# Layer stack of three attention kinds with pooling, convolution and recurrence

A Trainium2 kernel in raw Bass, and a series of changes to it. Each change is traced through the code, then its result is given.

The kernel streams weight pieces of SUB columns into four slots of RAW; the scalar engine copies each into WH, the vector engine writes the remainder into WL, and the tensor engine multiplies both parts into alternating halves of GP. Three attentions (DSA, SWA, MOBA) run between these multiplications: each of these three engines calls its tick functions after a piece, and a unit's scores, softmax, transposes and value products fall on fixed ticks. Score rows pass through LOG, transposes through PT and outputs through OP, while the gpsimd engine loads bias rows from DRAM. All order between engines comes from semaphores written by hand: `hi_ready`, `lo_ready` and `subs_used` guard the weight slots, `psum_free` and `lo_taken` the GP halves, and pairs such as `log_ready` and `log_free` guard the attention buffers. The vector engine writes the final tiles and the sync engine sends them out in the five groups of LAST.

## The inputs

The reference program's inputs, by name, type and shape:

~~~text
x: float32 [1, 256, 2048]
rel_bias: float32 [32, 32]
even_norm: float32 [1, 2048]
even_w_in: float32 [1, 2048, 5328]
even_pool_w: float32 [1, 4, 256, 256]
even_pool_scale: float32 [1, 1024]
even_q_gain: float32 [1, 64]
even_k_gain: float32 [1, 64]
even_w_out: float32 [1, 2048, 2048]
odd_norm: float32 [1, 2048]
odd_w_in: float32 [1, 2048, 4608]
odd_q_gain: float32 [1, 64]
odd_k_gain: float32 [1, 64]
odd_sinks: float32 [1, 32]
odd_w_out: float32 [1, 2048, 2048]
norm_mix_g_2: float32 [1, 2048]
w_in_2: float32 [1, 2048, 14336]
gate_b_2: float32 [1, 6144]
rel_table_2: float32 [32, 8]
w_attn_o_2: float32 [1, 1024, 2048]
lru_conv_w_2: float32 [1, 4, 1024]
lru_conv_b_2: float32 [1, 1024]
lru_wa_2: float32 [1, 8, 128, 128]
lru_ba_2: float32 [1, 1024]
lru_wx_2: float32 [1, 8, 128, 128]
lru_bx_2: float32 [1, 1024]
lru_lambda_2: float32 [1, 1024]
w_lru_o_2: float32 [1, 1024, 2048]
sc_conv_w_2: float32 [1, 3, 1024]
w_sc_o_2: float32 [1, 1024, 2048]
w_out_2: float32 [1, 2048, 2048]
norm_mlp_g_2: float32 [1, 2048]
w_mlp_up_2: float32 [1, 2048, 8192]
w_mlp_down_2: float32 [1, 8192, 2048]
final_g_2: float32 [2048]
~~~

## The kernel

This version passes the check below. Parts that the changes do not touch are left out, as marked.

~~~python
import math
from contextlib import ExitStack, contextmanager
import numpy as np
import concourse.bass as bass
from concourse import mybir
F32 = mybir.dt.float32
F32R = mybir.dt.float32r
ALU = mybir.AluOpType
ACT = mybir.ActivationFunctionType
AX_X = mybir.AxisListType.X
P = 128
T = 256
D = 2048
NT = D // P
HALF = NT // 2
UNIT = HALF * T
EPS = 1e-6
NEG = -1.0e30
SUB = 1024
AHEAD = 4
BLK = 4 * P
DSA_HEADS, SWA_HEADS, MOBA_HEADS = 16, 32, 8
HD = 64
MHD = 128
TOPK = 64
TAKEN = -3.0e38
FUTURE = -1.0e38
ROWS = 384
LN1P_TERMS = 11
POOL_WINDOWS = (2, 4, 8, 16)
# ... lines 31 to 34 left out
MIX_BLOCKS = L3_BLOCKS + 48
OUT_BLOCKS = MIX_BLOCKS + 8
# ... lines 37 to 46 left out
LAST = ((0, 4), (4, 4), (8, 4), (12, 2), (14, 2))
WARM = 24
SMALL = {}
N_SMALL = 0
# ... lines 51 to 57 left out
    def __init__(self, sem):
        self.sem, self.base, self.i, self.step = sem, 0, None, 0
    @property
    def value(self):
        return self.base if self.i is None else self.i * self.step + self.base
    def add(self, n=1):
        self.base += n
        return self.value
# ... lines 66 to 81 left out
    def banks(self, u):
        return [[0, 2], [1, 3]]
    def packs(self, u):
        blocks = [(h, kt) for h in range(4) for kt in range(self.units[u][1] + 1)]
        return [blocks[k:k + 4] for k in range(0, len(blocks), 4)]
    def n_banks(self, u):
        return sum(len(self.banks(v)) for v in range(u))
    def n_packs(self, u):
        return sum(len(self.packs(v)) for v in range(u))
    def n_flushes(self, u):
        return sum(last for *_, last in self.units[:u])
    def due(self, tick):
        return [(u, tick - at, (tick - at - 6 - self.units[u][1]) if self.units[u][2] else None)
                for u, at in enumerate(self.at) if 0 <= tick - at <= 13]
    def gate_at(self, u):
        return {(SWA_HEADS, 5): 4, (SWA_HEADS, 9): 5}.get((self.heads, u), 3)
    def high_at(self, u):
        last = u == len(self.units) - 1
        return self.gate_at(u) + (0 if last or (self.heads, u) in ((SWA_HEADS, 5), (SWA_HEADS, 9)) else 1)
def index_banks(qt):
    n = 4 // (qt + 1)
    return [[h0 + 2 * m + odd for m in range(n)] for h0 in range(0, DSA_HEADS, 2 * n) for odd in range(2)]
DSA = Attention(DSA_HEADS, HD, 0, [L1_ATTEND + 2 + n for n in (0, 4, 7, 10, 14, 18, 21, 24)])
SWA = Attention(SWA_HEADS, HD, DSA_HEADS,
                [start + n for start in L2_START for n in ((0, 4, 7, 10) if start < L2_START[3] else (0, 3, 6, 9))])
MOBA = Attention(MOBA_HEADS, MHD, DSA_HEADS + SWA_HEADS, [5, 12, 19, 26])
FLUSHED = (1, 2, 3, 6) + tuple(range(7, 19))
BEFORE = {}
# ... lines 110 to 114 left out
def build(nc, x_in, w_in, small_in_dram, tables_in, onehot_in, const_in, out):
    n_subs = w_in.shape[0]
    bias_rows = nc.dram_tensor("bias_rows", [DSA_HEADS + SWA_HEADS + MOBA_HEADS, ROWS], F32, kind="Internal")
# ... lines 118 to 123 left out
    def view(name, shape, offset, dt=F32):
        return nc.alloc_sbuf_tensor_at(name, shape, dt, offset=offset)
    with ExitStack() as ctx:
        def sem(name):
            return ctx.enter_context(nc.semaphore(name))
        X = fixed("X", [P, NT, T])
        RAW = fixed("RAW", [P, AHEAD, SUB])
        WH = fixed("WH", [P, AHEAD, SUB], F32R)
        WL = fixed("WL", [P, AHEAD, SUB], F32R)
        H2 = fixed("H2", [P, NT, 2, T], F32R)
        HH, HL = H2[:, :, 0, :], H2[:, :, 1, :]
        g_at = place[0]
        G2 = fixed("G2", [P, NT, 2, T], F32R)
        GH, GL = G2[:, :, 0, :], G2[:, :, 1, :]
        s_at = place[0]
        S = fixed("S", [P, 8 * HALF, T])
# ... lines 140 to 144 left out
        SQACC = fixed("SQACC", [P, 2, T])
        LO = fixed("LO", [P, 2, T])
        pts_at = place[0]
        pts = fixed("pts", [P, 2, 512])
        TF = fixed("TF", [P, 512])
# ... lines 150 to 159 left out
        def unit(k):
            return s_at + 4 * UNIT * k
        def gunit(k):
            return g_at + 4 * UNIT * k
        def col(name, k=0, n=1):
            a = SMALL[name] + k
            return small[:, a:a + n]
        TABS = view("TABS", [33, 96], unit(7) + 4 * 3 * ROWS)
        SQTMP = view("SQTMP", [P, 2, T], pts_at)
        ONEHOT = view("ONEHOT", [33, 3, ROWS], unit(6))
        ROWS_SB = view("ROWS_SB", [32, 3, ROWS], unit(7))
        EA, EB, KT1, IKT = S[:, 40, :], S[:, 41, :], S[:, 42, :], S[:, 43, :]
        V1 = view("V1", [P, 2, P], unit(5) + 16 * T)
        IW = view("IW", [P, 2, P], unit(5) + 20 * T)
        SCORE = view("SCORE", [P, 384], unit(5) + 24 * T)
        TOP8 = view("TOP8", [P, 2, 8], unit(5) + 30 * T)
        INV = view("INV", [P, 4, 16], unit(5) + 30 * T + 64)
        RELU = view("RELU", [P, 2, 512], gunit(0))
# ... lines 178 to 180 left out
        WINDOW = [view(f"WINDOW{k}", [P, HALF, T], gunit(k)) for k in range(2)]
# ... lines 182 to 190 left out
        SCH, SCL = SC2[:, :, 0, :], SC2[:, :, 1, :]
        XC2 = view("XC2", [P, HALF, 2, T], gunit(2), F32R)
        XCH, XCL = XC2[:, :, 0, :], XC2[:, :, 1, :]
        LRU_I = view("LRU_I", [P, HALF, T], gunit(2))
        LRU_A = view("LRU_A", [P, HALF, T], gunit(3))
        LRU_A2 = view("LRU_A2", [P, HALF, T], pts_at)
        LRU_M = S[:, 24:32, :]
        XC = S[:, 56:64, :]
        SP8 = view("SP8", [P, 8, HALF], rq_at)
        MIX = S[:, 0:16, :]
        SG = S[:, 16:18, :]
        MT = S[:, 20:22, :]
        YT = S[:, 22:24, :]
        UT = S[:, 0:2, :]
        UU = S[:, 4:6, :]
        LAST_SQ = S[:, 8:12, :]
        LBUF = {a: view(f"L{n}", [P, 2, 4, T], o) for n, (a, o) in
                enumerate(((DSA, unit(7)), (SWA, unit(5)), (MOBA, gunit(2))))}
        BBUF = {a: view(f"B{n}", [P, 2, 4, T], o) for n, (a, o) in
                enumerate(((DSA, unit(6)), (SWA, unit(6)), (MOBA, unit(7))))}
        GP = ctx.enter_context(nc.psum_tensor("GP", [P, 2, 4, T], F32))
        LOG = ctx.enter_context(nc.psum_tensor("LOG", [P, 2, 512], F32))
        PT = ctx.enter_context(nc.psum_tensor("PT", [P, 4, P], F32))
        OP = ctx.enter_context(nc.psum_tensor("OP", [P, 512], F32))
        def gate_sums(gate, n):
            if gate == 0:
                return LOG[:, n // 2, (n % 2) * T:(n % 2 + 1) * T]
            return OP[:, (n % 2) * T:(n % 2 + 1) * T] if n >= 2 else PT[:, 2 * n:2 * n + 2, :].rearrange("p b q -> p (b q)")
        def halves_of(block):
            return GP[:, block % 2].rearrange("p (n h) t -> p n h t", h=2)
        raw_full = [sem(f"raw_full{k}") for k in range(AHEAD)]
        hi_ready, lo_ready, subs_used = sem("hi_ready"), sem("lo_ready"), sem("subs_used")
        psum_free, lo_taken = sem("psum_free"), sem("lo_taken")
        consts_in = sem("consts_in")
        gain_in, small_in, sq0_ready = sem("gain_in"), sem("small_in"), sem("sq0_ready")
        x_in_sem = [sem(f"x_in{k}") for k in range(4)]
        hh_ready, hl_ready = sem("hh_ready"), sem("hl_ready")
        gh_ready, gl_ready = sem("gh_ready"), sem("gl_ready")
        sq_ready, ssq_done = sem("sq_ready"), sem("ssq_done")
        var_ready, std_ready = sem("var_ready"), sem("std_ready")
        gate_ready = sem("gate_ready")
# ... lines 232 to 256 left out
        def _(sp):
            for k in range(AHEAD):
                sp.dma_start(X[:, 4 * k:4 * k + 4, :], x_in[:, 4 * k:4 * k + 4, :]).then_inc(x_in_sem[k], 16)
                sp.dma_start(RAW[:, k, :], w_in[k]).then_inc(raw_full[k], 16)
            with sp.Fori(1, n_subs // AHEAD) as i:
                for k in range(AHEAD):
                    sp.wait_ge(lo_ready, AHEAD * i + (k + 1 - AHEAD))
                    sp.dma_start(RAW[:, k, :], w_in[AHEAD * i + k]).then_inc(raw_full[k], 16)
            for n, (t, k) in enumerate(LAST):
                sp.wait_ge(out_ready, n + 1)
                sp.dma_start(out[:, t:t + k, :], S[:, 16 + t:16 + t + k, :]).then_inc(out_done, 16)
            sp.wait_ge(out_done, 16 * len(LAST))
        @block.tensor
        def _(pe):
# ... lines 271 to 276 left out
            def take_high():
                pe.wait_ge(hi_ready, sub.value + 1)
                return sub.base % AHEAD
            def by_halves(o, w, r, start, stop):
                for m in range(2):
                    c = slice(HD * m, HD * m + HD)
                    mm = pe.matmul(o[c], w[:, c], r, start=start, stop=stop, skip_group_check=True)
                return mm
            def take_sub():
                pe.wait_ge(lo_ready, sub.value + 1)
                return sub.base % AHEAD
            def open_block():
                if blk.base >= 2:
                    pe.wait_ge(psum_free, blk.value - 1)
                blk.add()
                return blk.base - 1
            def gemm(R2, nkt=NT, k0=0, ready=None, tiles=None, tick=None):
                ps = halves_of(open_block())
                for j in range(nkt // 4):
                    if ready is not None:
                        done, before, step = ready
                        pe.wait_ge(done, before + step * (j + 1))
                    slot = take_high()
                    wh = WH[:, slot].rearrange("p (k n) -> p k n", k=4)
                    wl = WL[:, slot].rearrange("p (k n) -> p k n", k=4)
                    for k in range(4):
                        if tiles is not None:
                            pe.wait_ge(hl_ready, tiles + 4 * j + k + 1)
                        for n in range(2):
                            pe.matmul(ps[:, n], wh[:, k, n * P:(n + 1) * P], R2[:, k0 + 4 * j + k],
                                      start=(j == 0 and k == 0), stop=False, skip_group_check=True)
                    take_sub()
                    for k in range(4):
                        for n in range(2):
                            mm = pe.matmul(ps[:, n, 1, :], wl[:, k, n * P:(n + 1) * P], R2[:, k0 + 4 * j + k, 0, :],
                                           start=False, stop=(4 * j + k == nkt - 1), skip_group_check=True)
                    mm.then_inc(subs_used, 1)
                    sub.add()
                    if tick:
                        tick(j)
            def gemm_pair(R2, tiles, waits, tick):
                halves, n = [], 0
                for b, pairs in ((0, range(6)), (1, range(6)), (0, (6, 7)), (1, (6, 7))):
                    if pairs[0] == 0:
                        halves.append(GP[:, open_block() % 2])
                    for j in pairs:
# ... lines 323 to 327 left out
                        for k in range(2):
                            kt = tiles[2 * j + k]
                            for m in range(4):
                                c = slice(m * P, (m + 1) * P)
                                mm = three(halves[b][:, m], wh[:, k, c], wl[:, k, c], R2[:, kt],
                                           start=(j == 0 and k == 0 and m % 2 == 0), stop=(j == 7 and k == 1))
                        mm.then_inc(subs_used, 1)
                        sub.add()
                        tick(n)
                        n += 1
            def gemms(n, R2):
                with loop(pe, n, [(sub, 4 * AHEAD), (blk, 4)]):
                    for _ in range(4):
                        gemm(R2)
            def ssq(n):
                pe.wait_ge(sq_ready, n + 1)
                pe.matmul(OP[:, 0:T], ones[:, :], SQACC[:, 0, :], start=True, stop=False)
                pe.matmul(OP[:, 0:T], ones[:, :], SQACC[:, 1, :], start=False, stop=True)\
                  .then_inc(ssq_done, 1)
            def transposes(src, wait, done, free):
                pe.wait_ge(*wait)
                if pt_free[0]:
                    pe.wait_ge(*pt_free[0])
                for b, ap in enumerate(src):
                    mm = pe.transpose(PT[:, b, :], ap, ident[:, :])
                mm.then_inc(done, 1)
                pt_free[0] = free
            def attend(a, tick, q_of, k_of, v_of):
                u0, bank0, pk0, f0 = BEFORE[a]
                L = LBUF[a]
                for u, d, flush in reversed(a.due(tick)):
                    chunk, qt, _ = a.units[u]
                    nk, packs = P * (qt + 1), a.packs(u)
                    bank, pk, fl = bank0 + a.n_banks(u), pk0 + a.n_packs(u), f0 + a.n_flushes(u)
                    if d == 0:
                        if bank >= 2:
                            pe.wait_ge(log_free, bank)
                        turns = [(m, b) for m in range(2) for b in range(2)]
                        for m, b in turns if a.hd == HD else sorted(turns, key=lambda t: t[1]):
                            h = a.banks(u)[b][m]
                            mm = pe.matmul(LOG[:, (bank + b) % 2, m * nk:(m + 1) * nk],
                                           q_of(4 * chunk + h, qt), k_of(4 * chunk + h, nk),
                                           start=True, stop=True, skip_group_check=True)
                            if m == 1:
                                mm.then_inc(log_ready, 1)
                    if d - 5 in range(len(packs)):
                        k = d - 5
                        transposes([L[:, u % 2, h, kt * P:(kt + 1) * P] for h, kt in packs[k]],
                                   (p_ready, u0 + u + 1), pt_ready, (pt_taken, pk + k + 1))
                    if d - 6 in range(len(packs)):
                        k = d - 6
                        pe.wait_ge(pt_taken, pk + k + 1)
                        if k == 0 and chunk % a.per == 0 and fl:
                            pe.wait_ge(o_ready, fl)
                        for b, (h, kt) in enumerate(packs[k]):
                            c = (4 * (chunk % a.per) + h) * a.hd
                            mm = by_halves(OP[:, c:c + a.hd], pts[:, (pk + k) % 2, b * P:(b + 1) * P],
                                           v_of(4 * chunk + h, kt), start=(c == 0 and kt == 0), stop=(kt == qt))
                        mm.then_inc(pv_done, 1)
                    if flush == 2:
                        transposes([o_sb[:, b * P:(b + 1) * P] for b in range(4)],
                                   (o_ready, fl + 1), ot_ready, (ot_taken, fl + 1))
            def bias_tables():
                pe.wait_ge(consts_in, 16 * 4)
                pe.wait_ge(psum_free, 1)
                for k, o in enumerate((LOG[0:32, 0, 0:ROWS], LOG[32:64, 1, 0:ROWS], OP[64:96, 0:ROWS])):
                    mm = pe.matmul(o, TABS[0:33, 32 * k:32 * k + 32], ONEHOT[0:33, k, :], start=True, stop=True)
                mm.then_inc(rows_done, 1)
            pe.wait_ge(consts_set, 1)
            for _ in range(WARM):
                pe.matmul(OP[:, 0:P], ones[:, :], ones[:, :], start=True, stop=True)
            gemm(H2, tiles=0)
            def half_rows(tile_of):
                return lambda h, qt: S[HD * (h % 2):HD * (h % 2) + HD, tile_of(h), qt * P:(qt + 1) * P]
            def index(n):
                if n == 0:
                    pe.wait_ge(psum_free, 5)
                if n >= 2:
                    pe.wait_ge(idx_free, n)
                qt, even = [(qt, heads) for qt in (1, 0) for heads in index_banks(qt)][n]
                nk = P * (qt + 1)
                for m, h0 in enumerate(even):
                    for b in range(2):
                        h, r = h0 + b, slice(HD * b, HD * b + HD)
                        mm = pe.matmul(LOG[:, b, m * nk:(m + 1) * nk],
                                       S[r, h // 2, qt * P:(qt + 1) * P], IKT[r, 0:nk],
                                       start=True, stop=True, skip_group_check=True)
                        if m == len(even) - 1:
                            mm.then_inc(idx_ready, 1)
            def tick1(n):
                if n == 0:
                    ssq(0)
                if n == 4:
                    bias_tables()
                if n == 5:
                    transposes([(EA, EB)[b // 2][:, (b % 2) * P:(b % 2 + 1) * P] for b in range(4)],
                               (psum_free, 1), once["va_transposed"], (once["va_taken"], 1))
                if n == 7:
                    pe.wait_ge(once["ksq1"], 1)
                    pe.wait_ge(rows_copied, 1)
                    pe.matmul(LOG[:, 0, 0:T], ones[0:HD, :], KSQ1[0:HD, :], start=True, stop=True)\
                      .then_inc(once["ksq1_summed"], 1)
                if n - L1_INDEX - 1 in range(0, 12, 2):
                    index(n - L1_INDEX - 1)
                if n == L1_QUERIES + 2:
                    pe.wait_ge(once["q1_squared"], 1)
                    pe.wait_ge(idx_free, 12)
                    for qt in range(2):
                        for t in range(HALF):
                            c = DSA_HEADS * qt + 2 * t
                            mm = by_halves(LOG[:, 1, c:c + 2], SQ1[:, t, qt * P:(qt + 1) * P], pair[:, :],
                                           start=True, stop=True)
                    mm.then_inc(once["q1_summed"], 1)
                if n == DSA.at[0]:
                    pe.wait_ge(once["dsa_operands"], 1)
                attend(DSA, n, half_rows(lambda h: HALF + h // 2),
                       lambda h, nk: KT1[HD * (h % 2):HD * (h % 2) + HD, 0:nk],
                       lambda h, kt: V1[:, kt, HD:2 * HD])
            for b in range(20):
                gemm(H2, tick=lambda j: tick1(4 * b + j))
            for half in range(2):
# ... lines 449 to 453 left out
                for g in range(2):
                    for k in range(2):
                        for n in range(2):
                            c = slice(n * P, (n + 1) * P)
                            kt = 4 * half + 2 * g + k
                            mm = three(ps[:, 2 * g + n], wh[:, g, k, c], wl[:, g, k, c], G2[:, kt],
                                       start=(k == 0 and n == 0), stop=(k == 1))
                mm.then_inc(subs_used, 1)
                sub.add()
                tick1(L1_POOL + half)
# ... lines 464 to 468 left out
            def tick2(n):
# ... lines 470 to 472 left out
                if n == 4:
                    pe.wait_ge(once["ksq2"], 1)
                    pe.wait_ge(log_free, BEFORE[SWA][1])
                    for a in range(2):
                        r = slice(HD * a, HD * a + HD)
                        mm = pe.matmul(LOG[r, 0, :].rearrange("p (a t) -> p a t", a=2), ones[r, 0:HD],
                                       KSQ2[r, :, :], start=True, stop=True, skip_group_check=True)
                    mm.then_inc(once["ksq2_summed"], 1)
                if n in L2_START:
                    pe.wait_ge(kv_head_ready, L2_START.index(n) + 1)
# ... lines 483 to 485 left out
                if n in L2_SUMS:
# ... lines 487 to 489 left out
                    for qt in range(2):
                        for t in range(4):
                            c = 8 * qt + 2 * t
                            mm = by_halves(PT[:, 0, c:c + 2], SQ2[:, t, qt * P:(qt + 1) * P], pair[:, :],
                                           start=True, stop=True)
                    mm.then_inc(q2_summed, 1)
                    pt_free[0] = (q2_taken, j + 1)
            for b in range(16):
# ... lines 498 to 513 left out
            def lru_gates(half):
                if half == 0:
                    pe.wait_ge(once["xc_lo"], 1)
                    pe.wait_ge(log_free, BEFORE[MOBA][1] + MOBA.n_banks(4))
                    pe.wait_ge(*pt_free[0])
                else:
# ... lines 520 to 556 left out
            for k in range(6):
# ... lines 558 to 560 left out
                mm = pe.matmul(OP[:, 0:T], ones[:, :], src, start=(k == 0), stop=(k == 5))
            mm.then_inc(ssq_done, 1)
        @block.scalar
        def _(act):
# ... lines 565 to 568 left out
            def splits(n, tick=None):
                for j in range(n):
                    slot = sub.base % AHEAD
                    act.wait_ge(raw_full[slot], raw[slot].add(16))
                    if sub.i is not None or sub.base >= AHEAD:
                        act.wait_ge(subs_used, sub.value - (AHEAD - 1))
                    act.activation(WH[:, slot], RAW[:, slot], ACT.Copy).then_inc(hi_ready, 1)
                    sub.add()
                    if tick:
                        tick(j)
            def block_splits(tick=None, subs=4):
                splits(subs, tick)
                leave_low(subs)
            def leave_low(subs):
                act.wait_ge(subs_used, used.add(subs))
                if blk.base:
                    act.wait_ge(psum_free, blk.value)
                blk.add()
                act.activation(LO[:, :, :], halves_of(blk.base - 1)[:, :, 1, :], ACT.Copy).then_inc(lo_taken, 1)
            def wide_splits(n, tick=None):
                splits(n, tick)
                used.add(n)
                blk.add()
            def root(src, dst):
                act.wait_ge(var_ready, var.add())
                act.activation(dst, src, ACT.Sqrt).then_inc(std_ready, 1)
            def token_root():
                root(TF[:, 0:T], TF[:, T:])
            def h_hi(gain, t0, n, ready):
                act.wait_ge(*ready)
                for k in range(n):
                    act.activation(HH[:, bass.ds(t0 + k, 1), :], X[:, bass.ds(t0 + k, 1), :], ACT.Copy,
                                   scale=small[:, bass.ds(t0 + (SMALL[gain] + k), 1)]).then_inc(hh_ready, 1)
            def paired_residual_blocks(gain, tick):
                wide_splits(14, tick)
# ... lines 604 to 624 left out
            def attend(a, tick):
                u0, _, pk0, f0 = BEFORE[a]
                L = LBUF[a]
                due = [(u, d, flush, a.units[u][0], a.units[u][1], f0 + a.n_flushes(u))
                       for u, d, flush in a.due(tick)]
                for u, d, flush, chunk, qt, fl in due:
# ... lines 631 to 637 left out
                    if flush == 2:
                        act.wait_ge(ot_ready, fl + 1)
                        if fl:
                            act.wait_ge(gl_ready, FLUSHED[fl - 1])
                        act.activation(TF[:, :].rearrange("p (b q) -> p b q", b=4), PT[:, :, :],
                                       ACT.Copy).then_inc(ot_taken, 1)
                for u, d, flush, chunk, qt, fl in due:
                    if d == 3:
# ... lines 646 to 655 left out
                for u, d, flush, chunk, qt, fl in due:
                    if flush == a.high_at(u):
                        t0 = 4 * (a.n_flushes(u) // 2) + (HALF if a is DSA else 0)
                        act.wait_ge(ot_taken if a is MOBA else gated, fl + 1)
                        act.activation(GH[:, t0:t0 + 4, qt * P:(qt + 1) * P],
                                       TF[:, :].rearrange("p (b q) -> p b q", b=4), ACT.Copy).then_inc(gh_ready, 1)
            act.dma_start(small[:, 0:NT], small_in_dram[:, 0:NT]).then_inc(gain_in, 16)
            act.wait_ge(consts_set, 1)
            act.activation(gg[:, 0:1], ones[:, 0:1], ACT.Copy).then_inc(act_step, 1)
            act.dma_start(TABS[:, :], tables_in).then_inc(consts_in, 16)
            act.dma_start(ONEHOT[:, :, :], onehot_in).then_inc(consts_in, 16)
            act.dma_start(ident[:, :], const_in[:, 0:P]).then_inc(consts_in, 16)
            act.dma_start(INV[:, :, :], const_in[:, P:P + 64].rearrange("p (g t) -> p g t", g=4))\
               .then_inc(consts_in, 16)
            act.dma_start(small[:, NT:], small_in_dram[:, NT:]).then_inc(small_in, 16)
            act.wait_ge(gain_in, 16)
            for n in range(4):
                h_hi("g_even", 4 * n, 4, (x_in_sem[n], 16))
                splits(1)
            for n in range(4):
                act.activation(S[:, 16 + 4 * n:20 + 4 * n, :], X[:, 4 * n:4 * n + 4, :], ACT.Square)\
                   .then_inc(sq0_ready, 1)
                if n % 2:
                    splits(1)
# ... lines 680 to 682 left out
            def tick1(n):
                if n == 4:
                    act.wait_ge(psum_free, 1)
                    act.activation(KSQ1[0:HD, :], EA[0:HD, :], ACT.Square).then_inc(once["ksq1"], 1)
                if n == 8:
                    root(TF[:, 0:T], TF[:, T:])
                if n - L1_INDEX - 1 in range(12):
                    k = n - L1_INDEX - 1
                    act.wait_ge(idx_ready, k + 1)
                    if k >= 2:
                        act.wait_ge(relu_used, k - 1)
                    act.activation(RELU[:, k % 2, :], LOG[:, k % 2, :], ACT.Relu).then_inc(idx_free, 1)
                if n == L1_QUERIES:
                    act.wait_ge(psum_free, 9)
                    act.activation(SQ1[:, :, :], S[:, HALF:2 * HALF, :], ACT.Square).then_inc(once["q1_squared"], 1)
                if n == L1_QUERIES + 4:
                    root(TF[:, 0:32], TF[:, T:T + 32])
                attend(DSA, n)
                if n in L1_SILU:
                    half = L1_SILU.index(n)
                    act.wait_ge(psum_free, 15 + 2 * half)
                    g = S[:, 16 + 4 * half:20 + 4 * half, :]
                    act.activation(g, g, ACT.Silu).then_inc(silu1, 1)
                if n == L1_POOL - 5:
                    act.wait_ge(once["pooled"], 1)
                    act.activation(GH[:, 0:8, :], S[:, 0:8, :], ACT.Copy).then_inc(once["pooled_hi"], 1)
                if n in (L1_POOL - 8, L1_POOL):
                    half = n // L1_POOL
                    act.wait_ge(psum_free, L1_PROJ - 2 + 2 * half)
                    g = S[:, 32 + 4 * half:36 + 4 * half, :]
                    act.activation(g, g, ACT.Silu).then_inc(once["silu_pool"], 1)
            for b in range(20):
                block_splits(lambda j: tick1(4 * b + j))
            for half in range(2):
                wide_splits(1, lambda j: tick1(L1_POOL + half))
                act.wait_ge(psum_free, blk.value)
                act.activation(GH[:, 4 * half:4 * half + 4, :], S[:, 24 + 4 * half:28 + 4 * half, :], ACT.Copy)\
                   .then_inc(gh_ready, 1)
# ... lines 721 to 751 left out
            with loop(act, 2, rounds):
                for _ in range(4):
                    block_splits()
            def lru_sigmoids(gate, half):
                dst, b = ((LRU_M, "ba"), (LRU_I, "bx"))[gate]
                for n in range(4):
# ... lines 758 to 862 left out
        def _(dve):
# ... lines 864 to 868 left out
            def splits(n, tick=None):
                for j in range(n):
                    slot = sub.base % AHEAD
                    dve.wait_ge(hi_ready, sub.value + 1)
                    dve.tensor_tensor(WL[:, slot], RAW[:, slot], WH[:, slot].bitcast(F32), ALU.subtract)\
                       .then_inc(lo_ready, 1)
                    sub.add()
                    if tick:
                        tick(j)
            def step(ins):
                ins.then_inc(dve_step, 1)
                dve.wait_ge(dve_step, steps_n.add())
# ... lines 881 to 884 left out
            def whole(dst, n=4):
                used.add(n)
                dve.wait_ge(lo_taken, lo.add())
                blk.add()
                return dve.tensor_tensor(dst, halves_of(blk.base - 1)[:, :, 0, :], LO[:, :, :], ALU.add)
            def rs_of(n):
                return rs[:, None, :].to_broadcast([P, n, T])
            def times_rs(dst):
                step(whole(dst))
                dve.tensor_tensor(dst, dst, rs_of(2), ALU.mult).then_inc(psum_free, 1)
            def variance(src, n, var, ready):
                dve.wait_ge(*ready)
                return dve.tensor_scalar(var, src, 1.0 / n, EPS, ALU.mult, ALU.add).then_inc(var_ready, 1)
# ... lines 898 to 904 left out
            def rsqrt(src, n, var, tmp, y, ready):
                variance(src, n, var, ready)
                rsqrt_of(var, tmp, y)
            def token_norm(n):
                rsqrt(OP[:, 0:T], D, TF[:, 0:T], TF[:, T:], rs[:, :], (ssq_done, n + 1))
            def h_lo(gain, t0, n):
                for k in range(n):
                    s = bass.ds(t0 + k, 1)
                    dve.wait_ge(hh_ready, hh.add())
                    dve.scalar_tensor_tensor(out=HL[:, s, :], in0=X[:, s, :],
                                             scalar=small[:, bass.ds(t0 + (SMALL[gain] + k), 1)],
                                             in1=HH[:, s, :].bitcast(F32), op0=ALU.mult, op1=ALU.subtract)\
                       .then_inc(hl_ready, 1)
            def g_lo(dst, src, hi):
                dve.wait_ge(gh_ready, gh.add())
                dve.tensor_tensor(dst, src, hi.bitcast(F32), ALU.subtract).then_inc(gl_ready, 1)
# ... lines 921 to 926 left out
            def add_residual(t0):
                block_done(4)
                ps, s = halves_of(blk.base - 1), bass.ds(t0, 2)
                step(dve.tensor_tensor(X[:, s, :], ps[:, :, 0, :], X[:, s, :], ALU.add))
                dve.tensor_tensor(X[:, s, :], ps[:, :, 1, :], X[:, s, :], ALU.add).then_inc(psum_free, 1)
# ... lines 932 to 956 left out
            def attend(a, tick, scale, gate=None, mask=None):
                u0, bank0, pk0, f0 = BEFORE[a]
                L, B = LBUF[a], BBUF[a]
# ... lines 960 to 967 left out
                for u, d, flush, chunk, qt, fl in due:
                    if flush == 0:
# ... lines 970 to 976 left out
                        if fl:
                            dve.wait_ge(ot_ready, fl)
                        dve.tensor_tensor(o_sb[:, :].rearrange("p (h d) -> p h d", h=n),
                                          OP[:, :].rearrange("p (h d) -> p h d", h=n),
                                          r_sums[:, 0:n, None].to_broadcast([P, n, a.hd]), ALU.mult)\
                           .then_inc(o_ready, 1)
                for u, d, flush, chunk, qt, fl in due:
                    if gate is not None and flush == a.gate_at(u):
                        g = a.n_flushes(u) // 2
                        dve.wait_ge(gate, g + 1)
                        dve.wait_ge(ot_taken, fl + 1)
                        dve.tensor_tensor(tf, tf, S[:, 16 + 4 * g:20 + 4 * g, qt * P:(qt + 1) * P], ALU.mult)\
                           .then_inc(gated, 1)
                for u, d, flush, chunk, qt, fl in due:
                    if d == 1:
                        bank = bank0 + a.n_banks(u)
                        nk, gc = P * (qt + 1), a.row0 // 4 + chunk
                        if qt:
                            dve.wait_ge(bias_in[gc % 2], 16 * (gc // 2 + 1))
                        if u >= 2:
                            dve.wait_ge(pt_ready, pk0 + a.n_packs(u - 1))
                        for heads in a.banks(u):
                            dve.wait_ge(log_ready, bank + 1)
                            for m, h in enumerate(heads):
                                ins = dve.scalar_tensor_tensor(
                                    out=L[:, u % 2, h, 0:nk], in0=LOG[:, bank % 2, m * nk:(m + 1) * nk],
                                    scalar=scale(4 * chunk + h, qt), in1=B[:, gc % 2, h, nk - 1::-1],
                                    op0=ALU.mult, op1=ALU.add)
                            ins.then_inc(log_free, 1)
                            bank += 1
                        dve.wait_ge(log_free, bank)
                        if mask is not None:
                            step(dve.tensor_tensor(L[:, u % 2, :, 0:nk], L[:, u % 2, :, 0:nk],
# ... lines 1010 to 1013 left out
                            step(ins)
                            sink = col("sinks", 4 * chunk, 4)
                            step(dve.scalar_tensor_tensor(out=nm, in0=sink, scalar=-1.0, in1=nm,
                                                          op0=ALU.mult, op1=ALU.min))
                            ins = dve.tensor_tensor(sink_d[:, u % 4, :], sink, nm, ALU.add)
                        ins.then_inc(max_ready, 1)
            for n in range(4):
                h_lo("g_even", 4 * n, 4)
                splits(1)
            for k in (16, 24):
                dve.wait_ge(sq0_ready, 2 * (k // 8) - 2)
                step(dve.tensor_tensor(S[:, k:k + 4, :], S[:, k:k + 4, :], S[:, k + 4:k + 8, :], ALU.add))
                if k == 16:
                    splits(1)
            step(dve.tensor_tensor(S[:, 16:20, :], S[:, 16:20, :], S[:, 24:28, :], ALU.add))
            dve.tensor_tensor(SQACC[:, :, :], S[:, 16:18, :], S[:, 18:20, :], ALU.add).then_inc(sq_ready, 1)
            splits(1)
            dve.wait_ge(small_in, 16)
            dve.tensor_tensor(gg[:, 0:1], col("dsa_q"), col("dsa_k"), ALU.mult)
            step(dve.tensor_tensor(gg[:, 1:2], col("swa_q"), col("swa_k"), ALU.mult))
            splits(2)
            token_norm(0)
            step(whole(S[:, 40:42, :]))
            step(dve.tensor_tensor(S[:, 40:42, :], S[:, 40:42, :], rs_of(2), ALU.mult))
            for a in range(2):
                ins = dve.tensor_copy(IKT[HD * a:HD * a + HD, :], EB[0:HD, :])
            ins.then_inc(psum_free, 1)
            def scores(n):
                qt, heads = [(qt, heads) for qt in (1, 0) for heads in index_banks(qt)][n]
                nk, at = P * (qt + 1), 0 if qt else T
                score = SCORE[:, at:at + nk]
                dve.wait_ge(idx_free, n + 1)
                for m, h in enumerate(heads):
                    w = IW[:, qt, HD + h:HD + h + 1]
                    relu = RELU[:, n % 2, m * nk:(m + 1) * nk]
                    if h == 0:
                        step(dve.tensor_scalar(score, relu, w, None, ALU.mult))
                    else:
                        step(dve.scalar_tensor_tensor(out=score, in0=relu, scalar=w, in1=score,
                                                      op0=ALU.mult, op1=ALU.add))
                dve.sem_inc(relu_used, 1)
            def tick1(n):
                if n == 5:
                    dve.wait_ge(rows_done, 1)
                    dve.tensor_copy(ROWS_SB[:, 0, :], LOG[0:32, 0, 0:ROWS])
                    dve.tensor_copy(ROWS_SB[:, 1, :], LOG[32:64, 1, 0:ROWS])
                    dve.tensor_copy(ROWS_SB[:, 2, :], OP[64:96, 0:ROWS]).then_inc(rows_copied, 1)
                if n == 6:
                    dve.wait_ge(once["va_transposed"], 1)
                    dve.tensor_copy(V1[:, :, :], PT[:, 0:2, :])
                    dve.tensor_scalar(IW[:, :, :], PT[:, 2:4, :], DSA_HEADS ** -0.5 * HD ** -0.5, None, ALU.mult)\
                       .then_inc(once["va_taken"], 1)
                if n == 8:
                    rsqrt(LOG[:, 0, 0:T], HD, TF[:, 0:T], TF[:, T:], RK1[:, :], (once["ksq1_summed"], 1))
                    for a in range(2):
                        ins = dve.scalar_tensor_tensor(out=KT1[HD * a:HD * a + HD, :], in0=EA[0:HD, :],
                                                       scalar=gg[0:HD, 0:1], in1=RK1[0:HD, :], op0=ALU.mult,
                                                       op1=ALU.mult)
                    step(ins)
                    dve.wait_ge(once["va_taken"], 1)
                if n - L1_INDEX - 2 in range(12):
                    scores(n - L1_INDEX - 2)
                if n == L1_INDEX + 14:
                    dve.sem_inc(score_ready, 1)
                if n == L1_QUERIES + 4:
                    rsqrt(LOG[:, 1, 0:32], HD, TF[:, 0:32], TF[:, T:T + 32], rq[:, 0:32], (once["q1_summed"], 1))
                    step(dve.tensor_scalar(rq[:, 0:32], rq[:, 0:32], HD ** -0.5, None, ALU.mult))
                if n - L1_QUERIES in range(TOPK // 4):
                    if n == L1_QUERIES:
                        dve.wait_ge(score_causal, 1)
                    qt = n % 2
                    score = SCORE[:, T * (1 - qt):T * (1 - qt) + P * (qt + 1)]
                    step(dve.max(TOP8[:, qt, :], score))
                    step(dve.match_replace(score, TOP8[:, qt, :], score, TAKEN))
                if n == L1_ATTEND:
                    step(dve.tensor_scalar(SCORE[:, :], SCORE[:, :], 0.5 * (TAKEN + FUTURE), NEG, ALU.is_gt,
                                           ALU.mult))
                    dve.sem_inc(once["dsa_operands"], 1)
                attend(DSA, n, lambda h, qt: rq[:, 16 * qt + h:16 * qt + h + 1], gate=silu1,
                       mask=lambda qt: SCORE[:, 0:T] if qt else SCORE[:, T:])
                if n == L1_POOL - 4:
                    dve.wait_ge(once["pooled_hi"], 1)
                    dve.tensor_tensor(GL[:, 0:8, :], S[:, 0:8, :], GH[:, 0:8, :].bitcast(F32), ALU.subtract)\
                       .then_inc(once["pooled_lo"], 1)
# ... lines 1098 to 1174 left out
            def short_conv(t):
                step(dve.tensor_tensor(S[:, 40 + t, :], S[:, 40 + t, :], S[:, 48 + t, :], ALU.mult))
                taps(S[:, 48 + t, :], S[:, 40 + t, :], t, "sc_w", 3)
# ... lines 1178 to 1260 left out
            for branch in range(3):
# ... lines 1262 to 1264 left out
                with loop(dve, 4, steps) as i:
                    for b in range(2):
# ... lines 1267 to 1270 left out
                        whole(YT, 2).then_inc(psum_free, 1)
                        dve.wait_ge(psum_free, blk.value)
                        dve.wait_ge(gate_ready, gr.add())
                        if branch == 0:
# ... lines 1275 to 1299 left out
                            hidden(8 * i + 2 * b)
                if g < 3:
                    with loop(dve, 2, adds) as i:
                        for b in range(4):
                            splits(4)
                            add_residual(8 * i + 2 * b)
            def last_gain(t0):
                for t in (t0, t0 + 1):
                    ins = dve.tensor_scalar(S[:, 16 + t, :], X[:, t, :], col("g_final", t), None, ALU.mult)
                return ins
            for b in range(8):
                splits(min(4, n_subs - sub.base))
                add_residual(2 * b)
                if b:
                    last_gain(2 * b - 2)
            dve.wait_ge(psum_free, blk.value)
            step(last_gain(14))
            token_norm(4)
            for t, k in LAST:
                s = S[:, 16 + t:16 + t + k, :]
                dve.tensor_tensor(s, s, rs_of(k), ALU.mult).then_inc(out_ready, 1)
        @block.gpsimd
        def _(pool):
            steps_n = Count(pool_step)
            def step(ins):
                ins.then_inc(pool_step, 1)
                pool.wait_ge(pool_step, steps_n.add())
# ... lines 1327 to 1339 left out
            def load_biases(a, chunks):
                for chunk in chunks:
                    gc = a.row0 // 4 + chunk
                    if chunk >= 2:
                        u = a.units.index((chunk - 2, 0, (chunk - 2) % a.per == a.per - 1))
                        pool.wait_ge(log_free, BEFORE[a][1] + a.n_banks(u + 1))
                    elif BEFORE[a][1]:
                        pool.wait_ge(log_free, BEFORE[a][1])
                    src = bass.AP(bias_rows, (a.row0 + 4 * chunk) * ROWS, [[1, P], [ROWS, 4], [1, T]])
                    pool.dma_start(BBUF[a][:, gc % 2], src).then_inc(bias_in[gc % 2], 16)
# ... lines 1350 to 1353 left out
            pool.sem_inc(consts_set, 1)
            pool.wait_ge(rows_copied, 1)
            for k, a in enumerate((DSA, SWA, MOBA)):
                pool.dma_start(bias_rows.ap()[a.row0:a.row0 + a.heads, :], ROWS_SB[0:a.heads, k, :])\
# ... lines 1358 to 1393 left out
def shape_constants():
# ... lines 1395 to 1407 left out
    return onehot, const
def blocks(w, cols, wide=256, tiles=range(NT)):
    w = w[:, cols]
    k, n = w.shape
# ... lines 1412 to 1415 left out
def paired(subs):
    order = [*range(6), *range(8, 14), 6, 7, 14, 15]
    return subs[order]
# ... lines 1419 to 1448 left out
def tiles(v):
    return np.asarray(v, np.float32).reshape(-1, P).T
def kernel(**a):
# ... lines 1452 to 1454 left out
    twice = lambda v: np.tile(np.asarray(v, np.float32).reshape(HD, 1), (2, 1))
# ... lines 1456 to 1472 left out
    ins = [nc.dram_tensor(n, v.shape, F32, kind="ExternalInput").ap() for n, v in arrays.items()]
    out = nc.dram_tensor("y_dram", [P, NT, T], F32, kind="ExternalOutput").ap()
# ... lines 1475 to 1479 left out
~~~

## The check

Each version is built for the chip and then run in the instruction-level simulator with its race detector on. The run must end, and the outputs must be finite and agree with the reference within bounds. A version can fail by a data race (a PSUM bank conflict among them), a semaphore race, a deadlock, NaN or inf, wrong values, a read of memory that it has not written, or a refusal by the build. The simulator fills memory that was never written with NaN and refuses most reads of bytes that still belong to an earlier tile.

## Change 1, to the kernel above

~~~diff
--- before.py
+++ after.py
@@ -222,7 +222,7 @@
         hi_ready, lo_ready, subs_used = sem("hi_ready"), sem("lo_ready"), sem("subs_used")
         psum_free, lo_taken = sem("psum_free"), sem("lo_taken")
         consts_in = sem("consts_in")
-        gain_in, small_in, sq0_ready = sem("gain_in"), sem("small_in"), sem("sq0_ready")
+        small_in, sq0_ready = sem("small_in"), sem("sq0_ready")
         x_in_sem = [sem(f"x_in{k}") for k in range(4)]
         hh_ready, hl_ready = sem("hh_ready"), sem("hl_ready")
         gh_ready, gl_ready = sem("gh_ready"), sem("gl_ready")
@@ -659,7 +659,7 @@
                         act.wait_ge(ot_taken if a is MOBA else gated, fl + 1)
                         act.activation(GH[:, t0:t0 + 4, qt * P:(qt + 1) * P],
                                        TF[:, :].rearrange("p (b q) -> p b q", b=4), ACT.Copy).then_inc(gh_ready, 1)
-            act.dma_start(small[:, 0:NT], small_in_dram[:, 0:NT]).then_inc(gain_in, 16)
+            act.dma_start(small[:, 0:NT], small_in_dram[:, 0:NT]).then_inc(small_in, 16)
             act.wait_ge(consts_set, 1)
             act.activation(gg[:, 0:1], ones[:, 0:1], ACT.Copy).then_inc(act_step, 1)
             act.dma_start(TABS[:, :], tables_in).then_inc(consts_in, 16)
@@ -668,7 +668,7 @@
             act.dma_start(INV[:, :, :], const_in[:, P:P + 64].rearrange("p (g t) -> p g t", g=4))\
                .then_inc(consts_in, 16)
             act.dma_start(small[:, NT:], small_in_dram[:, NT:]).then_inc(small_in, 16)
-            act.wait_ge(gain_in, 16)
+            act.wait_ge(small_in, 16)
             for n in range(4):
                 h_hi("g_even", 4 * n, 4, (x_in_sem[n], 16))
                 splits(1)
@@ -1028,7 +1028,7 @@
             step(dve.tensor_tensor(S[:, 16:20, :], S[:, 16:20, :], S[:, 24:28, :], ALU.add))
             dve.tensor_tensor(SQACC[:, :, :], S[:, 16:18, :], S[:, 18:20, :], ALU.add).then_inc(sq_ready, 1)
             splits(1)
-            dve.wait_ge(small_in, 16)
+            dve.wait_ge(small_in, 32)
             dve.tensor_tensor(gg[:, 0:1], col("dsa_q"), col("dsa_k"), ALU.mult)
             step(dve.tensor_tensor(gg[:, 1:2], col("swa_q"), col("swa_k"), ALU.mult))
             splits(2)
~~~

The change drops gain_in, has both loads into small add to small_in, and lets the scalar engine wait for 16 and the vector engine for 32. Two things are to be checked: whether small_in at 16 means that small[:, 0:NT] has landed when h_hi reads its gains, and whether every vector read of the columns from NT on is behind the wait for 32.

Both loads into `small` are issued on the scalar queue: `small[:, 0:NT]` first, then `small[:, NT:]` after four loads of constants. The only wait between them is for `consts_set`, so both can be in flight, and each now adds 16 to `small_in`. The Trainium skill's page on DMA says that each engine adds its own 1 when its share has landed, and that two DMAs in flight on one semaphore can fill each other's count. Eight engines that have finished both loads give 8 + 8 = 16 while the other eight still owe their part of `small[:, 0:NT]`. So `act.wait_ge(small_in, 16)` can be met by increments of either load, and `h_hi` reads `small` as `scale` right behind it.

On the vector engine, `dve.wait_ge(small_in, 32)` needs 16 + 16, all of both loads, and stands before `col("dsa_q")`. The earlier `h_lo` steps read the `g_even` columns and each waits for `hh_ready`. That place holds. The scalar engine's wait for 16 is a semaphore race.

Verdict: it fails with a semaphore race.

Result: the version failed with a semaphore race.

~~~text
SemaphoreRace: Activation (I-13221) waits for semaphore $110 small_in >= 16, which can be met by Activation (I-13212) (incremented it to 16) and also by Activation (I-13219) (incremented it to 32): on hardware the wait may pass after either.
~~~

## Change 2, to the kernel above

~~~diff
--- before.py
+++ after.py
@@ -668,7 +668,7 @@
             act.dma_start(INV[:, :, :], const_in[:, P:P + 64].rearrange("p (g t) -> p g t", g=4))\
                .then_inc(consts_in, 16)
             act.dma_start(small[:, NT:], small_in_dram[:, NT:]).then_inc(small_in, 16)
-            act.wait_ge(gain_in, 16)
+            act.wait_ge(small_in, 16)
             for n in range(4):
                 h_hi("g_even", 4 * n, 4, (x_in_sem[n], 16))
                 splits(1)
~~~

The change makes the scalar engine wait on small_in instead of gain_in before its first h_hi calls, leaving both loads as they were. Two things are to be checked: whether small[:, 0:NT] is sure to have landed when h_hi reads it as scale, and whether the vector engine's h_lo reads of the same columns are ordered behind that load.

Both loads into `small` go out on the scalar queue, `small[:, 0:NT]` first and `small[:, NT:]` later, each over 128 partitions. By the Trainium skill's page on DMA such a transfer is split over k = 16 engines, each engine consumes its ring in order, and its +1 to the semaphore is a strongly ordered write that lands only after every earlier write of that engine. The second load alone raises `small_in`. A count of 16 therefore holds one increment from each of the 16 engines, and each of them has by then landed its share of the first load. `act.wait_ge(small_in, 16)` covers columns 0 to NT - 1, and it can be met, since its load is issued before the wait.

`h_lo` reads the same columns after `dve.wait_ge(hh_ready, hh.add())`, one count per tile. Each `hh_ready` comes from an `h_hi` activation on completion, and the scalar queue is strictly in order, so that activation stands behind the new wait. The vector reads are ordered behind the load through it.

Verdict: it passes the check.

Result: the version passed the check.

## Change 3, to the kernel above

~~~diff
--- before.py
+++ after.py
@@ -1053,17 +1053,16 @@
                                                       op0=ALU.mult, op1=ALU.add))
                 dve.sem_inc(relu_used, 1)
             def tick1(n):
-                if n == 5:
+                if n == 3:
                     dve.wait_ge(rows_done, 1)
-                    dve.tensor_copy(ROWS_SB[:, 0, :], LOG[0:32, 0, 0:ROWS])
-                    dve.tensor_copy(ROWS_SB[:, 1, :], LOG[32:64, 1, 0:ROWS])
-                    dve.tensor_copy(ROWS_SB[:, 2, :], OP[64:96, 0:ROWS]).then_inc(rows_copied, 1)
-                if n == 6:
+                    dve.tensor_copy(ROWS_SB[:, 0:2, :], LOG[0:32, :, 0:ROWS])
+                    dve.tensor_copy(ROWS_SB[:, 2, :], OP[0:32, 0:ROWS]).then_inc(rows_copied, 1)
+                if n == 4:
                     dve.wait_ge(once["va_transposed"], 1)
                     dve.tensor_copy(V1[:, :, :], PT[:, 0:2, :])
                     dve.tensor_scalar(IW[:, :, :], PT[:, 2:4, :], DSA_HEADS ** -0.5 * HD ** -0.5, None, ALU.mult)\
                        .then_inc(once["va_taken"], 1)
-                if n == 8:
+                if n == 6:
                     rsqrt(LOG[:, 0, 0:T], HD, TF[:, 0:T], TF[:, T:], RK1[:, :], (once["ksq1_summed"], 1))
                     for a in range(2):
                         ins = dve.scalar_tensor_tensor(out=KT1[HD * a:HD * a + HD, :], in0=EA[0:HD, :],
@@ -1303,21 +1302,15 @@
                         for b in range(4):
                             splits(4)
                             add_residual(8 * i + 2 * b)
-            def last_gain(t0):
-                for t in (t0, t0 + 1):
-                    ins = dve.tensor_scalar(S[:, 16 + t, :], X[:, t, :], col("g_final", t), None, ALU.mult)
-                return ins
             for b in range(8):
                 splits(min(4, n_subs - sub.base))
                 add_residual(2 * b)
-                if b:
-                    last_gain(2 * b - 2)
-            dve.wait_ge(psum_free, blk.value)
-            step(last_gain(14))
             token_norm(4)
-            for t, k in LAST:
-                s = S[:, 16 + t:16 + t + k, :]
-                dve.tensor_tensor(s, s, rs_of(k), ALU.mult).then_inc(out_ready, 1)
+            for t in range(NT):
+                ins = dve.scalar_tensor_tensor(out=S[:, 16 + t, :], in0=X[:, t, :], scalar=col("g_final", t),
+                                               in1=rs[:, :], op0=ALU.mult, op1=ALU.mult)
+                if t % 4 == 3:
+                    ins.then_inc(out_ready, 1)
         @block.gpsimd
         def _(pool):
             steps_n = Count(pool_step)
~~~

The change moves three vector steps of tick1 two ticks earlier, copies ROWS_SB from partitions 0:32 of LOG and OP, and fuses the final gain with rs. Two things are to be checked: whether bias_tables has written every element of LOG and OP that the copies read, and whether out_ready reaches each count the output loop over LAST awaits, with the awaited tiles finished.

`bias_tables` has three outputs: `LOG[0:32, 0, 0:ROWS]`, `LOG[32:64, 1, 0:ROWS]` and `OP[64:96, 0:ROWS]`; the third matmul raises `rows_done`. The vector engine waits for `rows_done` at 1 and then copies `LOG[0:32, :, 0:ROWS]`, that is partitions 0 to 31 of both banks. In bank 0 these 384 columns are written. In bank 1 only partitions 32 to 63 are, and the next matmul into LOG goes to bank 0 and waits for `rows_copied`, which follows this copy. Half of what the copy reads was never written. `OP[0:32, 0:ROWS]` is misplaced too: the warm-up and `ssq(0)` fill only columns 0 to 255 there.

The final loop raises `out_ready` when `t % 4 == 3`, at t = 3, 7, 11 and 15: four increments. LAST has five entries, and `sp.wait_ge(out_ready, n + 1)` asks for 5 at the last, so the sync engine would park there. That lies after the last residual block, while the copy of LOG comes at tick 3 of the first layer. The read of unwritten PSUM is met first.

Verdict: it reads memory that it has not written, or goes out of bounds.

Result: the version read memory that it had not written, or went out of bounds.

~~~text
RuntimeError: Attempt to read data for psum tensor LOG (id: 2) accessed memory that's partially uninitialized
~~~
